# A change to a kernel

A Trainium2 kernel in raw Bass. Each change is traced through the code before it is run; then its result is given, and at the end why.

## The inputs

From the reference program:

~~~python
D_MODEL = 2048
BATCH = 1
SEQ = 256
DEPTH = 2
DEC_BATCH = 8
DEC_SEQ = 4
PAST_LEN = 2048
PAGE_SIZE = 128
N_MIXERS = 2
HEAD_SIZE = 64
N_HEADS = D_MODEL // HEAD_SIZE
DECAY_LORA = max(32, int(round(D_MODEL ** 0.5 * 1.8 / 32)) * 32)
AAA_LORA = max(32, int(round(D_MODEL ** 0.5 * 1.8 / 32)) * 32)
MV_LORA = max(32, int(round(D_MODEL ** 0.5 * 1.3 / 32)) * 32)
GATE_LORA = max(32, int(round(D_MODEL ** 0.8 * 0.6 / 32)) * 32)
GN_EPS = 64e-5
LN_EPS = 1e-5
POOL_WINDOWS = (2, 4, 8, 16)
POOL_GROUPS = len(POOL_WINDOWS)
POOL_GROUP_WIDTH = D_MODEL // POOL_GROUPS
POOL_BUF = max(POOL_WINDOWS) - 1
D_FF = int(math.ceil(8 * D_MODEL / 3 / 256)) * 256
ALPHA = (2 * DEPTH) ** 0.25
BETA = (8 * DEPTH) ** -0.25
N_RWKV = (DEPTH + N_MIXERS - 1) // N_MIXERS
N_POOL = DEPTH // N_MIXERS
kernel_name = "rwkv7_pool_interleaved_deepnorm_step"
_drawn_inputs = setup_inputs
def setup_inputs(seed: int = 0) -> dict:
    key = jax.random.key(seed)
    ks = iter(jax.random.split(key, 40))
    nrm = lambda shape, s: jax.random.normal(next(ks), shape, jnp.float32) * s
    D, H, N = D_MODEL, N_HEADS, HEAD_SIZE
    G, W = POOL_GROUPS, POOL_GROUP_WIDTH
    nv = max(N_RWKV - 1, 1)
    return {
        "x_prompt": nrm((BATCH, SEQ, D), 1.0),
        "x_sample": nrm((DEC_BATCH, DEC_SEQ, D), 1.0),
        "state_wkv": nrm((N_RWKV, DEC_BATCH, H, N, N), 0.3),
        "state_shift": nrm((N_RWKV, DEC_BATCH, D), 1.0),
        "state_pool": nrm((N_POOL, DEC_BATCH, POOL_BUF, D), 1.0),
        "ln_g": 1.0 + nrm((DEPTH, 2, D), 0.05),
        "ln_b": nrm((DEPTH, 2, D), 0.02),
        "rw_mu": jax.random.uniform(next(ks), (N_RWKV, 6, D), jnp.float32),
        "rw_wr": nrm((N_RWKV, D, D), D ** -0.5),
        "rw_wk": nrm((N_RWKV, D, D), D ** -0.5),
        "rw_wv": nrm((N_RWKV, D, D), D ** -0.5),
        "rw_wo": nrm((N_RWKV, D, D), D ** -0.5 * BETA),
        "rw_w0": jax.random.uniform(next(ks), (N_RWKV, D), jnp.float32, -3.0, 1.0),
        "rw_w1": nrm((N_RWKV, D, DECAY_LORA), D ** -0.5),
        "rw_w2": nrm((N_RWKV, DECAY_LORA, D), 0.1 * DECAY_LORA ** -0.5),
        "rw_a0": nrm((N_RWKV, D), 0.1),
        "rw_a1": nrm((N_RWKV, D, AAA_LORA), D ** -0.5),
        "rw_a2": nrm((N_RWKV, AAA_LORA, D), 0.3 * AAA_LORA ** -0.5),
        "rw_v0": nrm((nv, D), 0.1),
        "rw_v1": nrm((nv, D, MV_LORA), D ** -0.5),
        "rw_v2": nrm((nv, MV_LORA, D), 0.3 * MV_LORA ** -0.5),
        "rw_g1": nrm((N_RWKV, D, GATE_LORA), D ** -0.5),
        "rw_g2": nrm((N_RWKV, GATE_LORA, D), GATE_LORA ** -0.5),
        "rw_kk": 0.85 + nrm((N_RWKV, D), 0.05),
        "rw_ka": 1.0 + nrm((N_RWKV, D), 0.05),
        "rw_rk": nrm((N_RWKV, H, N), 0.1),
        "rw_gn_g": 1.0 + nrm((N_RWKV, D), 0.05),
        "rw_gn_b": nrm((N_RWKV, D), 0.02),
        "pool_w": nrm((N_POOL, G, W, W), W ** -0.5 * BETA),
        "pool_scale": 1.0 + nrm((N_POOL, D), 0.1),
        "ffn_w_in": nrm((DEPTH, D, 2 * D_FF), D ** -0.5),
        "ffn_w_down": nrm((DEPTH, D_FF, D), D_FF ** -0.5 * BETA),
    }
def setup_inputs(seed=0):
    import zlib
    import numpy as np
    out = dict(_drawn_inputs(seed))
    spreads = {}
    factors = {'rw_w1': 5.821, 'rw_w2': 5.273, 'rw_kk': 12.206, 'rw_gn_g': 5.953, 'rw_gn_b': 21.806}
    for name, (base, spread) in spreads.items():
        noise = np.random.default_rng([zlib.crc32(name.encode()), seed]).standard_normal(out[name].shape)
        drawn = base * np.exp(spread * noise) if base else spread * noise
        out[name] = jnp.asarray(drawn.astype(out[name].dtype))
    for name, factor in factors.items():
        out[name] = (out[name] * factor).astype(out[name].dtype)
    return out
~~~

## The kernel

This version passes the check below. Parts that the changes do not touch are left out, as marked.

~~~python
from contextlib import ExitStack
import numpy as np
import concourse.bass as bass
from concourse import mybir
F32 = mybir.dt.float32
F32R = mybir.dt.float32r
ACT = mybir.ActivationFunctionType
ALU = mybir.AluOpType
D = 2048
SEQ = 256
NSEQ, NSTEP = 8, 4
NS = NSEQ * NSTEP
T = SEQ + NS
HN = 64
H = D // HN
FF = 5632
P = 128
KC = D // P
# ... lines 19 to 28 left out
CH = 64
SLAB = dict(first=4, ffn0=24, pool=176, ffn1=180)
OUT = dict(first=0, o=20, ffn0=36, pool=156, ffn1=172)
FFN_SLABS, FFN_OUTS = 76, 60
# ... lines 33 to 41 left out
GATE, EARLY = 2, 3
UNITS = [("gate", u, 0) for u in range(6)] + [("early", m, a) for m in range(KC) for a in range(EARLY)]
UNITS += [("gate", u, 0) for u in (6, 7)] + [("late", m, 0) for m in range(KC)]
AHEAD, SLOTS = 3, 6
MU_ROW = dict(r=0, w=1, k=2, v=3, a=4, g=5)
PCOL = dict(w0=96, a0=112, k_k=128, k_a=144, r_k=160, gn_g=176, gn_b=192, scale=208, ln_g=256, ln_b=320)
def shape_constants():
# ... lines 49 to 62 left out
    half = lambda m: np.tile(m, (2, 1))
# ... lines 64 to 69 left out
    inv = np.ones((4, 16), np.float32)
    for g in range(4):
        w = 2 << g
        inv[g] = w / np.minimum(w, np.arange(16) + 1).astype(np.float32)
# ... lines 74 to 79 left out
    inv = np.concatenate([np.tile(inv.reshape(1, 64), (P, 1)), sel.reshape(P, 128)], 1)
    return perm, wkv, inv.astype(np.float32)
NW = P + 8 * CH + 64 + 8 + T + 1
class Chain:
    def __init__(self, eng, sem, per=0):
        self.eng, self.sem, self.per, self.i, self.n = eng, sem, per, 0, 0
    def turn(self, i):
# ... lines 87 to 92 left out
def build(nc, x_prompt, x_sample, state_wkv, state_shift, state_pool, ln_g, ln_b, rw_mu, rw_wr, rw_wk, rw_wv,
# ... lines 94 to 97 left out
    with ctx:
# ... lines 99 to 116 left out
        OMU = at("OMU", [P, 96], F32, after("PAR"))
        CP = at("CP", [P, 4 * P], F32, after("OMU"))
# ... lines 119 to 121 left out
        MH = [None, None]
        ML = [None, None]
        MH[0] = at("MH0", [P, KC, T], F32R, after("LHL"))
        ML[0] = at("ML0", [P, KC, T], F32R, after("MH0"))
        MH[1] = at("MH1", [P, KC, T], F32R, after("ML0"))
        ML[1] = at("ML1", [P, KC, T], F32R, after("MH1"))
        R = at("R", [P, KC, T], F32, after("ML1"))
        XX = at("XX", [P, KC, T], F32, after("R"))
        assert base + after("XX") <= nc.sbuf_usable_end, (base, after("XX"), nc.sbuf_usable_end)
        PR, PH, PL = [], [], []
# ... lines 132 to 156 left out
        TILES = dict(
            UT=[P, 2 * NS], K=[P, T], V=[P, T], SG=[P, T], A=[P, T], KK=[P, T], RKP=[P, T], BON=[P, T],
            S0N=[P, 4, P], S0T=[P, NSEQ, HN],
            AR=[P, 2, T], BK=[P, 2 * T],
            CS=[P, T], CSX=[P, T], PC=[P, T],
            TOK=[P, 2, 4, P], TS=[P, 3, HN],
# ... lines 163 to 169 stand in the diff
            pass
        pairs = []
        for b in range(2):
# ... lines 173 to 205 left out
        PS = [ctx.enter_context(nc.psum_tensor(f"PS{i}", [P, 512], F32)) for i in range(8)]
# ... lines 207 to 227 left out
        D0, D1 = PS[6], PS[7]
        def one(t, c):
            return t[:, bass.ds(c, 1), :].rearrange("p a t -> p (a t)")
        def chunk(z, i):
            return 2 * i + z.b
        def par(name, c):
            return PAR[:, bass.ds(PCOL[name] + c, 1)]
# ... lines 235 to 262 left out
        pc_used = sem("pc_used")
# ... lines 264 to 276 left out
        hid_self = sem("hid_self")
        stores = sem("stores")
# ... lines 279 to 293 stand in the diff
                self.sem, self.steps, self.n, self.at = sem(f"{name}_pair{b}"), steps, len(steps), 0
            def done(self, ins, step):
                assert self.steps[self.at % self.n] == step, (step, self.steps[self.at % self.n])
                self.at += 1
                ins.then_inc(self.sem, 1)
# ... lines 299 to 301 left out
        for b, z in enumerate(pairs):
            z.pe, z.dve, z.act = Steps("pe", PE_STEPS, b), Steps("dve", DVE_STEPS, b), Steps("act", ACT_STEPS, b)
            z.npe, z.ndve, z.nact = (Steps("norm_" + n, steps, b) for n, steps in NORM_STEPS.items())
            z.dpe, z.ddve, z.dact = (Steps("dense_" + n, DENSE_STEPS[n], b) for n in ("pe", "dve", "act"))
            z.s0in, z.stored, z.store_done = sem(f"s0in{b}"), sem(f"stored{b}"), sem(f"store_done{b}")
        xkept = sem("xkept")
        xback = sem("xback")
# ... lines 309 to 326 stand in the diff
            for letter in order:
                if letter == "U":
# ... lines 329 to 364 left out
        ln = {n: sem("ln_" + n) for n in ("x", "mean", "cen", "sq", "var", "sd", "rstd", "scaled", "done", "lo", "sum", "pairs")}
        HALVED = {0: 0, 2: KC}
        st = {n: sem("st_" + n) for n in ("x", "c", "cm", "fix", "shift", "sq", "tree", "all", "mean", "off", "cen", "d2", "var",
# ... lines 368 to 381 left out
        def _(sp):
# ... lines 383 to 406 left out
            def fetch(p):
                for j in range(PIECES):
                    slot = j % 3
                    sp.wait_ge(pc_lo, p * PIECES + (j + 1))
                    cs = bass.ds(p * P, P)
# ... lines 412 to 429 left out
            for e, (kind, m, a) in enumerate(UNITS):
# ... lines 431 to 433 left out
                else:
                    k0 = a if kind == "early" else EARLY
# ... lines 436 to 463 left out
            for q in range(4):
                cs = slice(q * 512, (q + 1) * 512)
# ... lines 466 to 572 left out
        def _(pe):
            def three(out, wh, wl, xh, xl, first, last):
                pe.matmul(out, wh, xh, start=first, stop=False)
                pe.matmul(out, wh, xl, start=False, stop=False)
                return pe.matmul(out, wl, xh, start=False, stop=last)
# ... lines 578 to 623 left out
            hr = [slice(0, HN), slice(HN, P)]
            def flat(t):
                return t.rearrange("p a b -> p (a b)")
            def await_step(steps, step, i, turn=0):
                value = steps.value(step, i, turn)
                if not isinstance(i, int):
                    value = pe.to_reg(value)
                    pe.wait_ge(const_in, 16)
                pe.wait_ge(steps.sem, value)
            def pair(z, p, i, part, done):
                PA, PB, PC = z.B
                blocks = [(t, h, r) for t in range(2) for h in range(2) for r in range(2)]
                def norm(step):
                    if done is None:
                        return
# ... lines 639 to 644 stand in the diff
                        z.npe.done(pe.matmul(PC[:, 0:T], HEADAVG, z.YT, start=True, stop=True), "var")
                if part == DENSE:
                    def ready(steps, step, turn=0):
                        await_step(steps, step, i, turn)
                    def arrived(j):
                        pe.wait_ge(pc_lo, p * PIECES + (j + 4))
                    other = pairs[1 - z.b]
                    ago = z.b - 1
                    def columns(bank, j, k0, xh, xl):
                        arrived(j)
                        slot = j % 3
                        for k in range(4):
# ... lines 657 to 681 stand in the diff
                        yield
                    yield
                    return
                if part == NORM:
# ... lines 686 to 699 left out
                def per_head(bank, col, lhs, rhs):
                    for q in hr:
                        x = rhs(q)
                        n = x.shape[1] * (x.shape[2] if len(x.shape) > 2 else 1)
                        ins = pe.matmul(bank[q, col:col + n], lhs(q), x, start=True, stop=True)
                    return ins
                if part == FRONT:
# ... lines 707 to 712 stand in the diff
                    yield
                    norm("var")
                    yield
                    await_step(z.ndve, "cen", i, -1)
                    await_step(z.nact, "var", i, -1)
                    await_step(z.act, "s0t", i)
                    await_step(z.dact, "v", i)
                    await_step(z.dve, "feats", i)
                    feats = [z.AR[:, 0, :], z.BF[:, :], z.BK[:, z.KF_AT:2 * T], z.V]
# ... lines 722 to 731 left out
                    await_step(z.act, "tok", i)
# ... lines 733 to 742 left out
                for lv in LEVELS[part]:
                    await_step(z.dve, f"turn{lv - 1}" if lv else "turn", i)
# ... lines 745 to 750 left out
                    if lv == 2:
                        await_step(z.act, "qt", i)
                        for b in range(NSEQ):
                            for h in range(2):
                                ins = pe.matmul(PA[hr[h], 320 + b * 8:320 + (b + 1) * 8], z.S0T[hr[h], b, :], z.WR[hr[h], b, :],
                                                start=True, stop=True)
                    if lv == 3:
                        await_step(z.dve, "uvx", i)
                        for h in range(2):
                            ins = pe.matmul(PA[hr[h], :], z.TS[hr[h], 1, :], z.UVX[hr[h], :, :],
                                            start=True, stop=True)
                    if lv == 4:
                        await_step(z.dve, "snw2", i)
                        for b in range(4):
                            ins = pe.transpose(PA[:, b * P:(b + 1) * P], z.UVX[:, 2 * b:2 * b + 2, :], IDN)
                    z.pe.done(ins, f"x{lv}")
                    yield
                    if lv == 0:
                        await_step(z.dve, "masks", i)
                    await_step(z.dve, f"x{lv}", i)
                    ins = blockwise(PB, 0, lambda q, u: z.XL[q, u, :], lambda q, u: z.TT[q, 1, u, :])
                    if lv == 0:
                        ins = per_head(PB, 256, lambda q: z.XL[q, 4, :], lambda q: z.TT[q, 1, 4, :])
                    if lv == 1:
                        await_step(z.act, "wr", i)
                        ins = per_head(PA, 224, lambda q: z.MVS[q, :], lambda q: z.TT[q, 1, 4, 0:NS])
                    if lv == 2:
                        ins = per_head(PA, 256, lambda q: z.UT[q, :], lambda q: CP[q, q])
                    if lv == 4:
                        ins = blockwise(PC, 256, lambda q, u: z.KA[q, u, :], lambda q, u: z.TOK[q, u // 2, 3, hr[u % 2]])
                    z.pe.done(ins, f"t{lv}")
                    yield
                if part == FRONT:
                    return
                await_step(z.act, "mv", i)
# ... lines 786 to 795 left out
                col = lambda t, r: slice(t * P + r * CH, t * P + (r + 1) * CH)
                def state(c):
                    t, rr = c // 2, hr[c % 2]
# ... lines 799 to 805 left out
                for t in range(2):
                    for h in range(2):
                        pe.matmul(PA[hr[h], t * P:(t + 1) * P], z.TOK[:, t, 3, hr[h]], z.KR[:, t, h, :], start=t == 0,
                                  stop=False)
                yield
                for c in range(1, 4):
# ... lines 812 to 834 stand in the diff
            weave("D" * PHASES[DENSE], pair, (0, 0, DENSE))
            pe.wait_ge(wkv_const, 16)
            def units():
                bank = [D0, D1]
                n = 0
                def take_output(n):
                    if n < 2:
                        pe.wait_ge(pairs[1].dact.sem, pairs[1].dact.value("v", KC // 2 - 1))
                    else:
                        pe.wait_ge(*evicted(n - 2))
                for e, (kind, m, a) in enumerate(UNITS):
                    pe.wait_ge(pc_lo, 3 + ALL + e + 1)
                    slot = e % SLOTS
                    if kind == "gate":
                        for c in range(2):
                            take_output(n)
                            for k in range(2):
                                cs = slice((2 * k + c) * P, (2 * k + c + 1) * P)
# ... lines 853 to 857 left out
                        ins.then_inc(pc_used, 1)
# ... lines 859 to 861 left out
                    k0 = 4 * (EARLY if kind == "late" else a)
                    if first:
                        take_output(n)
                    pe.wait_ge(ygl_ready, k0 + 4)
# ... lines 866 to 868 left out
                    ins.then_inc(pc_used, 1)
# ... lines 870 to 876 left out
            def layer_norm(k):
                if k == 2:
                    mean_of(range(13, KC))
                else:
                    pe.wait_ge(ln["x"], KC)
                    pe.matmul(PS[4][:, 0:T], AVG, SUM[:, :], start=True, stop=True).then_inc(ln["mean"], 1)
# ... lines 883 to 908 left out
            def ffn(layer, lnk):
                for g in range(2):
                    s0 = SLAB[f"ffn{layer}"] + g * FFN_SLABS
# ... lines 912 to 945 left out
                    def outputs(i, js):
                        for j in js:
# ... lines 948 to 951 left out
                            for k in range(HH2):
                                kk = (j % 2) * HH2 + k
# ... lines 954 to 1017 left out
        def _(act):
# ... lines 1019 to 1041 left out
            def low_rank(j, n, rows, f):
                act.wait_ge(slab_used, SLAB["first"] + 2 + n + 1)
                if j >= 2:
                    act.wait_ge(lhl_ready, j - 1)
                act.activation(R[0:rows, 14 + j % 2, :], PS[n % 4][0:rows, 0:T], f).then_inc(lh_ready, 1)
                act.wait_ge(lh_ready, j + 1)
                act.activation(LHH[0:rows, j, :], R[0:rows, 14 + j % 2, :], ACT.Copy).then_inc(lhh_ready, 1)
            def last_mix(c):
                if c % 4 == 0:
                    act.wait_ge(*place_given("v", c))
                act.activation(MIXV[:, c, :], X[:, c, 1:T + 1], ACT.Copy,
                               scale=OMU[:, MU_ROW["v"] * KC + c:MU_ROW["v"] * KC + c + 1]).then_inc(tm_ready, 1)
# ... lines 1054 to 1059 left out
            for n, name in enumerate(FIRST):
# ... lines 1061 to 1069 left out
                else:
# ... lines 1071 to 1079 left out
                    act.activation(R[:, c, :], PS[n % 4][:, 0:T], ACT.Copy).then_inc(out_free, 1)
            hr = [slice(0, HN), slice(HN, P)]
            def flat(t):
                return t.rearrange("p a b -> p (a b)")
            def unit_hi(e):
                if e < len(UNITS):
                    slot = e % SLOTS
                    act.wait_ge(*landed(e))
                    act.wait_ge(pc_used, free_after(e))
                    act.activation(PH[slot][:, :], PR[slot][:, :], ACT.Copy).then_inc(pc_hi, 1)
            def piece_hi(p, j):
# ... lines 1091 to 1094 left out
                slot, round = j % 3, j // 3
                per = 64 if slot == 1 else 48
                act.wait_ge(pc_landed[slot], p * per + ((16, 48, 64)[round] if slot == 1 else 16 * round + 16))
                act.wait_ge(pc_used, p * PIECES + (j + 1))
                rows, n = (DL, 2 * P) if j == 4 else (P, 512)
                act.activation(PH[slot][0:rows, 0:n], PR[slot][0:rows, 0:n], ACT.Copy).then_inc(pc_hi, 1)
            def pair(z, p, i, part, done):
                PA, PB, PC = z.B
                def await_step(steps, step, turn=0):
                    act.wait_ge(steps.sem, steps.value(step, i, turn))
                def norm(step):
                    if done is None:
                        return
                    if step == "sq":
                        act.wait_ge(z.ndve.sem, z.ndve.value("cen", done))
                        z.nact.done(act.activation(z.YT, one(R, chunk(z, done)), ACT.Square), "sq")
                    if step == "var":
                        act.wait_ge(z.npe.sem, z.npe.value("var", done))
                        z.nact.done(act.activation(z.YT, PC[:, 0:T], ACT.Copy, bias=GN_EPS), "var")
                    if step == "sd":
# ... lines 1115 to 1121 stand in the diff
                            await_step(z.dve, "feats", -1)
                            if not isinstance(i, int) or i:
                                act.wait_ge(z.ndve.sem, z.ndve.value("norm", i, -2))
# ... lines 1125 to 1140 stand in the diff
                        if ph in slots:
                            piece_hi(p, slots[ph])
                        yield
# ... lines 1144 to 1154 left out
                if part == FRONT:
                    await_step(z.dve, "csx")
# ... lines 1157 to 1162 left out
                    await_step(z.pe, "s0")
# ... lines 1164 to 1166 left out
                    await_step(z.pe, "tok")
# ... lines 1168 to 1175 left out
                for lv in LEVELS[part]:
                    if lv == 1:
                        await_step(z.pe, "x1")
                        act.activation(z.MVS[:, :], PA[:, 128:128 + HN], ACT.Copy)
                        act.activation(z.WR[:, :, 4:8], z.AR[:, 1, SEQ:T].rearrange("p (b t) -> p b t", b=NSEQ), ACT.Copy)
# ... lines 1181 to 1186 stand in the diff
                    yield
                    if lv == 1:
                        await_step(z.pe, "t1")
                        z.act.done(act.activation(z.QT[:, :], PA[:, 224:224 + NS], ACT.Copy), "qt")
# ... lines 1191 to 1197 left out
                for r in range(2):
                    act.activation(z.WT[:, :, r * CH:(r + 1) * CH],
                                   (PB, PC)[r][:, 0:128].rearrange("p (t s) -> p t s", t=2), ACT.Copy)
                act.activation(z.U[0:CH, 0, :], PA[0:CH, 0:P], ACT.Copy)
                z.act.done(act.activation(flat(z.Q[:, :, :]), PA[:, 0:256], ACT.Copy), "q")
# ... lines 1203 to 1211 stand in the diff
            piece_hi(0, 0)
            piece_hi(0, 1)
            begun = pair(pairs[0], 0, 0, DENSE, None)
# ... lines 1215 to 1224 left out
            def units():
                unit_hi(2)
                n = 0
                for e in range(len(UNITS) + 1):
                    unit_hi(e + AHEAD)
                    if e:
                        kind, m, a = UNITS[e - 1]
                        if kind == "gate":
                            for c in range(2 * m, 2 * m + 2):
                                act.wait_ge(yg_ready, c + 1)
                                act.activation(MH[0][:, c, :], R[:, c, :], ACT.Copy).then_inc(ygh_ready, 1)
                        if kind == "early" and a == EARLY - 1:
                            act.wait_ge(pc_used, 3 + ALL + e)
                            act.activation(OP[:, m, :], (D0, D1)[m % 2][:, 0:T], ACT.Copy).then_inc(early_ready, 1)
# ... lines 1239 to 1246 left out
            def third_hi(s0):
                act.wait_ge(raw_landed[2], 16 * (s0 // 4 + 1))
                if s0 == SLAB["ffn1"]:
                    act.wait_ge(pl["lo"], 4)
                act.activation(W3H[:, :], RAW[:, 2, :], ACT.Copy).then_inc(hi_ready, 1)
            def layer_norm(k):
                for q in range(4):
                    act.wait_ge(ln["cen"], 4 * (k // 2) + q + 1)
                    if q == 0:
                        act.activation(LNS[:, 1, 0:1], IDN[:, 0:1], ACT.Sqrt)
                    act.activation(SQ[:, 4 * q:4 * q + 4, :], X[:, 4 * q:4 * q + 4, 1:T + 1], ACT.Square)\
                       .then_inc(ln["sq"], 1)
                third_hi(SLAB["ffn0"] if k == 0 else SLAB["ffn1"])
                act.wait_ge(ln["var"], k // 2 + 1)
                act.activation(LNS[:, 0, :], PS[5][:, 0:T], ACT.Copy, bias=LN_EPS).then_inc(ln["sd"], 1)
# ... lines 1262 to 1269 left out
            def ffn(layer, n_after):
                for g in range(2):
                    s0 = SLAB[f"ffn{layer}"] + g * FFN_SLABS
# ... lines 1273 to 1387 left out
        def _(dve):
# ... lines 1389 to 1406 left out
            for c in range(KC):
# ... lines 1408 to 1413 left out
                if c % 4 == 3:
                    cs = slice(c - 3, c + 1)
# ... lines 1416 to 1435 left out
            def low_rank(j, rows):
                dve.wait_ge(lhh_ready, j + 1)
                dve.tensor_tensor(LHL[0:rows, j, :], R[0:rows, 14 + j % 2, :], LHH[0:rows, j, :].bitcast(F32),
                                  ALU.subtract).then_inc(lhl_ready, 1)
                dve.sem_inc(out_free, 1)
# ... lines 1441 to 1465 left out
            hr = [slice(0, HN), slice(HN, P)]
            def unit_lo(e):
                if e < len(UNITS):
                    slot = e % SLOTS
# ... lines 1470 to 1472 left out
            def piece_lo(p, j):
# ... lines 1474 to 1477 left out
                slot = j % 3
# ... lines 1479 to 1482 left out
            def pair(z, p, i, part, done):
                PA, PB, PC = z.B
                def await_step(steps, step, turn=0):
                    dve.wait_ge(steps.sem, steps.value(step, i, turn))
                def link(ins, step):
                    z.dve.done(ins, step)
                    await_step(z.dve, step)
                def norm(step):
                    if done is None:
                        return
                    c = chunk(z, done)
                    y = one(R, c)
                    def linked(ins, step):
                        z.ndve.done(ins, step)
                        dve.wait_ge(z.ndve.sem, z.ndve.value(step, done))
                    if step == "cen":
                        dve.wait_ge(z.npe.sem, z.npe.value("mean", done))
                        dve.wait_ge(z.dve.sem, z.dve.value("yout", done))
                        z.ndve.done(dve.tensor_tensor(y, y, PB[:, 0:T], ALU.subtract), "cen")
# ... lines 1502 to 1519 stand in the diff
                    return
                if part == NORM:
                    norm("cen")
# ... lines 1523 to 1534 left out
                if part == FRONT:
                    await_step(z.dact, "sg")
                    link(dve.tensor_tensor_scan(z.CS[:, :], NOTSTART, z.SG, 0.0, ALU.mult, ALU.add), "cs")
                    z.dve.done(dve.tensor_tensor(z.CSX[:, :], z.CS[:, :], z.SG, ALU.subtract), "csx")
                    norm("cen")
                    await_step(z.dact, "a")
                    link(dve.tensor_scalar(z.RKP, z.A, -1.0, par("k_a", p), ALU.add, ALU.mult), "kt")
                    link(dve.scalar_tensor_tensor(out=z.K, in0=z.RKP, scalar=1.0, in1=z.K, op0=ALU.add,
# ... lines 1543 to 1552 stand in the diff
                    dve.tensor_tensor(z.BF[:, :], z.BF[:, :], z.CS[:, :], ALU.mult)
# ... lines 1554 to 1559 stand in the diff
                        return (PA, PB)[h][:, 256 * f:256 * (f + 1)].rearrange("p (t n s) -> p t n s", t=2, n=2)[:, :, n, :]
                    def strict(to, f, h):
                        return dve.tensor_tensor(to[:, h:4:2, :], products(f, h, 0), bcast(M_CHUNK, 2), ALU.mult)
                    def diagonal(to, f, h):
                        four = [P, 2, 2, CH]
                        return dve.tensor_tensor(to[:, :, h, :].rearrange("p t (j s) -> p t j s", j=2),
                                                 products(f, h, 1).unsqueeze(2).broadcast_to(four),
                                                 M_INCL.rearrange("p (j s) -> p j s", j=2).unsqueeze(1).broadcast_to(four),
                                                 ALU.mult)
# ... lines 1569 to 1588 stand in the diff
                for lv in LEVELS[part]:
                    await_step(z.pe, f"x{lv}")
                    n = 4 if lv else 5
# ... lines 1592 to 1601 stand in the diff
                    if lv == 2:
                        z.dve.done(dve.tensor_tensor(z.TS[:, 2, :], PA[:, 256:256 + HN], z.TS[:, 2, :], ALU.add), "utc")
                    if lv == 3:
                        z.dve.done(dve.tensor_tensor(z.UVX[:, :, :], PA[:, :].rearrange("p (b v) -> p b v", b=NSEQ),
                                                     z.S0T[:, :, :], ALU.add), "snw")
                    if lv < 4:
                        await_step(z.dve, f"t{lv}")
                        z.dve.done(turned(4), f"turn{lv}")
                    if lv == 2:
                        await_step(z.dve, "utc")
# ... lines 1612 to 1624 left out
                await_step(z.pe, "s0c")
                z.dve.done(dve.tensor_scalar(z.ST[:, 1, :], PC[:, 384:384 + HN], z.PC[:, CH - 1:CH], None, ALU.mult),
                           "st0")
                yield
                for c in range(1, 4):
# ... lines 1630 to 1650 stand in the diff
                mu = PAR[:, MU_ROW["v"] * KC + c:MU_ROW["v"] * KC + c + 1]
                to = MIXV[:, c, :]
                dve.wait_ge(tm_ready, 4 + c + 1)
                dve.scalar_tensor_tensor(out=to[:, 0:SEQ], in0=X[:, c, 0:SEQ], scalar=mu, in1=to[:, 0:SEQ],
                                         op0=ALU.mult, op1=ALU.add)
                dve.scalar_tensor_tensor(out=to[:, SEQ:T], in0=XPS[:, c, :], scalar=mu, in1=to[:, SEQ:T],
                                         op0=ALU.mult, op1=ALU.add).then_inc(mt_ready, 1)
# ... lines 1658 to 1673 left out
            def units():
# ... lines 1675 to 1679 left out
                for e in range(len(UNITS) + 2):
# ... lines 1681 to 1685 left out
                    if 0 < e <= len(UNITS):
                        kind, m, a = UNITS[e - 1]
                        if kind == "gate":
                            for c in range(2 * m, 2 * m + 2):
                                z = pairs[c % 2]
                                dve.wait_ge(z.ndve.sem, z.ndve.value("done", c // 2))
                                if c % 2:
                                    dve.wait_ge(pc_used, 3 + ALL + e)
# ... lines 1694 to 1697 left out
                        if kind == "late":
                            dve.wait_ge(pc_used, 3 + ALL + e)
# ... lines 1700 to 1703 left out
                    if 0 <= b < 4:
                        cs = slice(4 * b, 4 * b + 4)
# ... lines 1706 to 1715 left out
                dve.wait_ge(z.ndve.sem, z.ndve.value("done", KC // 2 - 1))
# ... lines 1717 to 1771 left out
                    dve.tensor_tensor(four(q), four(q), every(CMS[:, 0, :]), ALU.subtract).then_inc(st["cen"], 1)
# ... lines 1773 to 1795 left out
            def ffn(layer, n_after):
                for g in range(2):
                    s0 = SLAB[f"ffn{layer}"] + g * FFN_SLABS
# ... lines 1799 to 1873 left out
            link = Chain(dve, pl["self"])
# ... lines 1875 to 1914 left out
                    dve.scalar_tensor_tensor(out=X[:, n, 1:T + 1], in0=PS[m][:, 0:T], scalar=par("scale", n),
                                             in1=X[:, n, 1:T + 1], op0=ALU.mult, op1=ALU.add).then_inc(out_free, 1)
# ... lines 1917 to 1969 left out
~~~

## The check

Each version is built for the chip and then run in the instruction-level simulator with its race detector on. The run must end, and the outputs must be finite and agree with the reference within bounds. A version can fail by a data race, a semaphore race, a deadlock, NaN or inf, wrong values, a read of memory that it has not written, or a refusal by the build. The simulator fills memory that was never written with NaN and refuses most reads of bytes that still belong to an earlier tile.

## Change 1, to the kernel above

~~~diff
--- before.py
+++ after.py
@@ -163,7 +163,7 @@
             RB=[P, 2, 2, P], KA=[P, 4, CH], KR=[P, 2, 2, P], LT=[P, 5, CH],
             TT=[P, 2, 5, CH], XL=[P, 5, CH],
             WR=[P, NSEQ, 8], QT=[P, NS], MVS=[P, HN], YS=[P, NS],
-            ST=[P, 2, HN], SPD=[P, HN], SOP=[P, HN])
+            ST=[P, 4, HN], SPD=[P, HN], SOP=[P, HN])
         SHARED = dict(MV=("BK", 4 * T, [P, 4, HN]), WT=("CS", 0, [P, 2, P]), Q=("CSX", 0, [P, 4, HN]),
                       U=("BK", 0, [P, 2, P]), UVX=("S0N", 0, [P, NSEQ, HN]), SOS=("S0N", 0, [P, 4, P]))
         class Tiles:
@@ -279,15 +279,15 @@
         final_stores = sem("final_stores")
         levels = [f"{n}{lv}" for lv in range(5) for n in ("x", "t")]
         later = [f"{n}{c}" for c in range(1, 4) for n in ("u", "s")]
-        PE_STEPS = (["s0", "tok", "prod"] + levels + ["q", "s0c"] + later + ["y"])
-        DVE_STEPS = (["cs", "csx", "kt", "kt2", "bfa", "rkp", "feats", "sm", "tit", "ti", "turn", "masks"]
+        PE_STEPS = (["s0", "tok", "prod"] + levels + ["q", "s0c"] + later + ["y", "fin"])
+        DVE_STEPS = (["cs", "csx", "kt", "kt2", "bfa", "feats", "rkp", "sm", "tit", "ti", "turn", "masks"]
                      + ["x0", "t0", "turn0", "x1", "t1", "turn1", "x2", "t2", "utc", "turn2", "uvx"]
                      + ["x3", "t3", "snw", "turn3", "snw2", "x4", "t4", "bonv", "st0"]
-                     + [f"{n}{c}" for c in range(1, 4) for n in ("spd", "u", "st")]
-                     + ["yr", "yout"])
-        ACT_STEPS = ["decays", "s0t", "tok", "wr", "qt", "sos", "mv", "q", "sop"]
-        DENSE_STEPS = dict(pe=["w", "kn"], act=["k", "kk", "sq", "sg", "a", "root", "v"], dve=["inv", "unit"])
-        NORM_STEPS = dict(pe=["mean", "var"], dve=["cen", "rstd", "norm", "scale", "done"], act=["sq", "var", "sd"])
+                     + [f"{n}{c}" for c in range(1, 4) for n in ("u", "st")]
+                     + ["yout"])
+        ACT_STEPS = ["decays", "s0t", "tok", "wr", "qt", "ys", "sos", "mv", "q", "spd1", "spd2", "spd3", "yr", "sop"]
+        DENSE_STEPS = dict(pe=["w", "kn"], act=["k", "kk", "sq", "sg", "a", "root", "v"], dve=["inv0", "inv1", "unit"])
+        NORM_STEPS = dict(pe=["mean", "var"], dve=["cen", "rstd", "norm", "done"], act=["sq", "var", "sd"])
         class Steps:
             def __init__(self, name, steps, b):
                 assert len(set(steps)) == len(steps)
@@ -309,18 +309,18 @@
         XKEEP = nc.dram_tensor("x_keep", [P, KC, T], F32, kind="Internal").ap()
         FRONT, BACK, NORM, DENSE = 0, 1, 2, 3
         LEVELS = [range(3), range(3, 5)]
-        PHASES = [11, 13, 5, 11]
-        ORDER = {"pe": "FDBDFBFDBFDBFDDFBDBFBDBFBFBDBFBDBDF", "dve": "FBFDFDBDBDFBDFFBDBFBBDFBDBDFBDFDBBF",
-                 "act": "FBFBDDFDDFDBBFDBDFBFBDBDFBFBFDDFBBB"}
+        PHASES = [11, 13, 5, 12]
+        ORDER = {"pe": "FDBDFBFDBFBDFFBDFBDFBDFBDFBDFBDBBDBD", "dve": "FBFDFDBDBDFBFFFBDFBDFBDFBDDFBDFBBBDBD",
+                 "act": "FBDFBDFDBFBDDFFBFBFDBFBDDFBDFBDBBBDD"}
         TAIL = {"pe": ("UFUBBUUFUBFUUFBUBFUBUUFUUFBUFUBUBUUFUBUUBUUBUFBUFU",
                        "BNUNBBBNBBNBBUNBUBUBBB",
                        "UNUUUUNUUNNN"),
-                "dve": ("UUFBUUUBFUBUFUUBFBFUFUBUUFUBFUBUUUUFBBUUBUUBFUUUFB",
-                       "NBBBBUNUBNBNBBNBBBBBU",
-                       "UUUUUNUUNNNUUUUUUN"),
-                "act": ("UUFUUBUBFUUFUUBBBUBFUFBUUBUBFUUFUFUUBUBUFUUFUFUUBUB",
-                       "NBUBUBNBBBNBNUBBUUBNBBUB",
-                       "NUUUNUUUUNUNN")}
+                "dve": ("UUFBUUUBFUBUFUUBFFBFUFUBUUFUBFUBUUUUFBBUUBUUBFUUUFB",
+                        "NBBBBUNUBNBNBBNBBBBBU",
+                        "UUUUUNUUNNNUUUUUUN"),
+                "act": ("UUFUUBUBFUUFUUBBBUBFUFUBUUBUBFUUFUFUUBUBUUFUUFUFUUBUB",
+                        "NBUBUBNBBBNBNUBBUUBNBBUB",
+                        "NUUUNUUUUNUNN")}
         def weave(order, program, *parts, units=None):
             running = {"FBND"[part]: program(pairs[b], 2 * i + b, i, part, normed[0] if normed else None)
                        for b, i, part, *normed in parts}
@@ -639,6 +639,7 @@
                     y = one(R, chunk(z, done))
                     if step == "mean":
                         await_step(z.dve, "yout", done)
+                        await_step(z.act, "yr", done)
                         z.npe.done(pe.matmul(PB[:, 0:T], HEADAVG, y, start=True, stop=True), "mean")
                     if step == "var":
                         await_step(z.nact, "sq", done)
@@ -657,25 +658,37 @@
                             ins = three(bank[:, 0:T], PH[slot][:, k * P:(k + 1) * P], PL[slot][:, k * P:(k + 1) * P],
                                         xh[:, k0 + k, :], xl[:, k0 + k, :], k0 + k == 0, k0 + k == KC - 1)
                         ins.then_inc(pc_used, 1)
+                    def half(bank, j, k0, part, xh, xl):
+                        if part == 0:
+                            arrived(j)
+                        slot = j % 3
+                        for k in (2 * part, 2 * part + 1):
+                            ins = three(bank[:, 0:T], PH[slot][:, k * P:(k + 1) * P], PL[slot][:, k * P:(k + 1) * P],
+                                        xh[:, k0 + k, :], xl[:, k0 + k, :], k0 + k == 0, k0 + k == KC - 1)
+                        if part == 1:
+                            ins.then_inc(pc_used, 1)
                     def low_rank(bank, n):
                         return three(bank[:, 0:T], PH[1][0:DL, n * P:(n + 1) * P], PL[1][0:DL, n * P:(n + 1) * P],
                                      LHH[0:DL, n, :], LHL[0:DL, n, :], True, True)
                     ready(other.dact, "root", ago)
                     for j in range(4):
                         columns(D0, j, 4 * j, MH[1], ML[1])
+                        if j == 3:
+                            ready(other.dact, "v", ago)
+                            arrived(4)
+                            z.dpe.done(low_rank(D1, 0), "w")
                         yield
-                    ready(other.dact, "v", ago)
-                    arrived(4)
-                    z.dpe.done(low_rank(D1, 0), "w")
-                    yield
                     ready(z.dact, "sq")
                     low_rank(D0, 1).then_inc(pc_used, 1)
-                    yield
                     ready(z.dact, "sg")
                     if isinstance(p, int) and p == 0:
                         pe.wait_ge(mixlo_ready, MIXED)
-                    for j in range(5, 9):
-                        columns(D1, j, 4 * (j - 5), MH[0], ML[0])
+                    columns(D1, 5, 0, MH[0], ML[0])
+                    yield
+                    for j in range(6, 9):
+                        half(D1, j, 4 * (j - 5), 0, MH[0], ML[0])
+                        yield
+                        half(D1, j, 4 * (j - 5), 1, MH[0], ML[0])
                         if j == 6:
                             ready(z.dact, "a")
                             z.dpe.done(pe.matmul(D0[:, 0:T], HEADS, z.YT, start=True, stop=True), "kn")
@@ -707,6 +720,7 @@
                     norm("mean")
                     pe.wait_ge(z.s0in, 64 * i + 64)
                     await_step(z.dve, "yout", i, -1)
+                    await_step(z.act, "yr", i, -1)
                     for b in range(4):
                         ins = pe.transpose(PA[:, b * P:(b + 1) * P], z.S0N[:, b, :], IDN)
                     z.pe.done(ins, "s0")
@@ -812,23 +826,26 @@
                     t, rr = c // 2, hr[c % 2]
                     await_step(z.dve, f"st{c - 1}", i)
                     for h in range(2):
-                        ins = pe.matmul((PB, PC)[h][rr, 448:512], z.WT[hr[h], t, rr], z.ST[hr[h], c % 2, :],
+                        ins = pe.matmul((PB, PC)[h][rr, 448:512], z.WT[hr[h], t, rr], z.ST[hr[h], c, :],
                                         start=True, stop=True)
                     z.pe.done(ins, f"u{c}")
-                    for h in range(2):
-                        pe.matmul(PA[hr[h], col(t, c % 2)], z.ST[hr[h], c % 2, :],
-                                  z.AR[hr[h], 1, c * CH:(c + 1) * CH], start=False, stop=False)
+                    if c == 3:
+                        for d in range(1, 4):
+                            for h in range(2):
+                                pe.matmul(PA[hr[h], col(d // 2, d % 2)], z.ST[hr[h], d, :],
+                                          z.AR[hr[h], 1, d * CH:(d + 1) * CH], start=False, stop=False)
                     yield
                     await_step(z.dve, f"u{c}", i)
                     z.pe.done(state(c), f"s{c}")
                     if c == 3:
                         for t in range(2):
                             for h in range(2):
-                                pe.matmul(PA[hr[h], t * P:(t + 1) * P], z.U[:, t, hr[h]], z.RB[:, t, h, :],
-                                          start=False, stop=t == 1)
+                                ins = pe.matmul(PA[hr[h], t * P:(t + 1) * P], z.U[:, t, hr[h]], z.RB[:, t, h, :],
+                                                start=False, stop=t == 1)
+                        z.pe.done(ins, "y")
                     yield
                 await_step(z.dve, "st3", i)
-                z.pe.done(per_head(PC, 128, lambda q: z.ST[q, 0, :], lambda q: CP[q, q]), "y")
+                z.pe.done(per_head(PC, 128, lambda q: z.ST[q, 0, :], lambda q: CP[q, q]), "fin")
                 yield
             pe.wait_ge(lhl_ready, 4)
             pe.wait_ge(out_free, 4 + len(FIRST))
@@ -1115,7 +1132,7 @@
                         act.wait_ge(z.nact.sem, z.nact.value("var", done))
                         z.nact.done(act.activation(z.YT, z.YT, ACT.Sqrt), "sd")
                 if part == DENSE:
-                    slots = {0: 2, 1: 3, 2: 4, 3: 5, 4: 6, 6: 7, 7: 8, 8: 9, 9: 10}
+                    slots = {0: 2, 1: 3, 2: 4, 3: 5, 4: 6, 5: 7, 7: 8, 9: 9, 11: 10}
                     for ph in range(PHASES[DENSE]):
                         if ph == 4:
                             act.wait_ge(pc_used, p * PIECES + 7)
@@ -1125,16 +1142,15 @@
                             z.dact.done(act.activation(z.K, D0[:, 0:T], ACT.Copy), "k")
                             z.dact.done(act.activation(z.KK, D0[:, 0:T], ACT.Copy, scale=par("k_k", p)), "kk")
                             z.dact.done(act.activation(z.YT, D0[:, 0:T], ACT.Square, scale=par("k_k", p)), "sq")
-                        if ph == 5:
                             await_step(z.dpe, "w")
                             z.dact.done(act.activation(z.SG, D1[:, 0:T], ACT.Sigmoid, bias=par("w0", p)), "sg")
-                        if ph == 6:
+                        if ph == 5:
                             act.wait_ge(pc_used, p * PIECES + 8)
                             z.dact.done(act.activation(z.A, D0[:, 0:T], ACT.Sigmoid, bias=par("a0", p)), "a")
-                        if ph == 8:
+                        if ph == 7:
                             await_step(z.dpe, "kn")
                             z.dact.done(act.activation(z.YT, D0[:, 0:T], ACT.Sqrt), "root")
-                        if ph == 10:
+                        if ph == 11:
                             act.wait_ge(pc_used, p * PIECES + 12)
                             await_step(z.dve, "bonv", -1)
                             z.dact.done(act.activation(z.V, D1[:, 0:T], ACT.Copy), "v")
@@ -1181,6 +1197,11 @@
                         z.act.done(act.activation(z.WR[:, :, 0:4],
                                                   PA[:, 192:192 + NS].rearrange("p (b t) -> p b t", b=NSEQ),
                                                   ACT.Copy), "wr")
+                    if lv == 2:
+                        await_step(z.dve, "x2")
+                        z.act.done(act.activation(z.YS[:, :].rearrange("p (b t) -> p b t", b=NSEQ),
+                                                  PA[:, 320:384].rearrange("p (b n) -> p b n", b=NSEQ)[:, :, 4:8],
+                                                  ACT.Copy), "ys")
                     if lv == 4:
                         await_step(z.pe, "x4")
                         z.act.done(act.activation(flat(z.SOS[:, :, :]), PA[:, :], ACT.Copy), "sos")
@@ -1203,9 +1224,14 @@
                 yield
                 yield
                 for c in range(1, 4):
-                    yield
-                    yield
-                await_step(z.pe, "y")
+                    await_step(z.dve, f"st{c - 1}")
+                    z.act.done(act.activation(z.SPD[:, :], z.ST[:, c, :], ACT.Copy,
+                                              scale=z.PC[:, (c + 1) * CH - 1:(c + 1) * CH]), f"spd{c}")
+                    yield
+                    yield
+                await_step(z.dve, "yout")
+                z.act.done(act.activation(one(R, p)[:, 0:SEQ], PA[:, 0:SEQ], ACT.Copy), "yr")
+                await_step(z.pe, "fin")
                 act.wait_ge(z.store_done, i + 1)
                 z.act.done(act.activation(z.SOP[:, :], PC[:, 128:128 + HN], ACT.Copy), "sop")
                 yield
@@ -1502,18 +1528,21 @@
                     if step == "rest":
                         dve.wait_ge(z.nact.sem, z.nact.value("sd", done))
                         linked(dve.reciprocal(z.YT, z.YT), "rstd")
-                        linked(dve.tensor_tensor(y, y, z.YT, ALU.mult), "norm")
-                        linked(dve.tensor_scalar(y, y, par("gn_g", c), par("gn_b", c), ALU.mult, ALU.add), "scale")
-                        z.ndve.done(dve.tensor_tensor(y, y, z.BON, ALU.add), "done")
+                        linked(dve.scalar_tensor_tensor(out=y, in0=y, scalar=par("gn_g", c), in1=z.YT, op0=ALU.mult,
+                                                        op1=ALU.mult), "norm")
+                        z.ndve.done(dve.scalar_tensor_tensor(out=y, in0=y, scalar=par("gn_b", c), in1=z.BON, op0=ALU.add,
+                                                             op1=ALU.add), "done")
                 if part == DENSE:
-                    slots = {0: 2, 1: 3, 2: 4, 3: 5, 4: 6, 6: 7, 7: 8, 8: 9, 9: 10}
+                    slots = {0: 2, 1: 3, 2: 4, 3: 5, 4: 6, 5: 7, 7: 8, 10: 9, 11: 10}
                     for ph in range(PHASES[DENSE]):
                         if ph in slots:
                             piece_lo(p, slots[ph])
+                        if ph == 8:
+                            await_step(z.dact, "root")
+                            z.ddve.done(dve.reciprocal(z.YT[:, 0:T // 2], z.YT[:, 0:T // 2]), "inv0")
                         if ph == 9:
-                            await_step(z.dact, "root")
-                            z.ddve.done(dve.reciprocal(z.YT, z.YT), "inv")
-                            await_step(z.ddve, "inv")
+                            z.ddve.done(dve.reciprocal(z.YT[:, T // 2:T], z.YT[:, T // 2:T]), "inv1")
+                            await_step(z.ddve, "inv1")
                             z.ddve.done(dve.scalar_tensor_tensor(out=z.KK, in0=z.YT, scalar=1e12, in1=z.KK, op0=ALU.min,
                                                                  op1=ALU.mult), "unit")
                         yield
@@ -1543,10 +1572,9 @@
                                                   op1=ALU.mult), "kt2")
                     await_step(z.ddve, "unit")
                     z.dve.done(dve.tensor_tensor(z.BF[:, :], z.KK, z.A, ALU.mult), "bfa")
-                    link(dve.scalar_tensor_tensor(out=z.RKP, in0=one(R, p), scalar=par("r_k", p), in1=z.K,
-                                                  op0=ALU.mult, op1=ALU.mult), "rkp")
                     yield
                     await_step(z.act, "decays")
+                    await_step(z.dve, "bfa")
                     dve.scalar_tensor_tensor(out=z.AR[:, 0, :], in0=z.KK, scalar=-1.0, in1=z.CSX[:, :], op0=ALU.mult,
                                              op1=ALU.mult)
                     dve.tensor_tensor(z.AR[:, 1, :], one(R, p), z.PC[:, :], ALU.mult)
@@ -1554,6 +1582,8 @@
                     dve.tensor_tensor(z.BK[:, T:T + NS], z.K[:, SEQ:T], z.CS[:, SEQ:T], ALU.mult)
                     z.dve.done(dve.tensor_tensor(z.BK[:, z.KF_AT:2 * T], z.K[:, 0:SEQ], z.CS[:, 0:SEQ], ALU.mult), "feats")
                     yield
+                    z.dve.done(dve.scalar_tensor_tensor(out=z.RKP, in0=one(R, p), scalar=par("r_k", p), in1=z.K,
+                                                        op0=ALU.mult, op1=ALU.mult), "rkp")
                     yield
                     await_step(z.pe, "prod")
                     def products(f, h, n):
@@ -1569,20 +1599,19 @@
                     strict(z.LT, 0, 0)
                     strict(z.LT, 0, 1)
                     z.dve.done(dve.tensor_tensor(z.LT[:, 4, :], PC[:, 0:64], MS_PROD, ALU.mult), "sm")
-                    strict(z.KA, 1, 0)
                     await_step(z.dve, "sm")
                     z.dve.done(dve.tensor_tensor(z.TT[:, 1, :, :], z.LT[:, :, :], bcast(M_ONE, 5), ALU.mult), "tit")
-                    strict(z.KA, 1, 1)
+                    strict(z.KA, 1, 0)
                     await_step(z.dve, "tit")
                     z.dve.done(dve.tensor_tensor(z.TT[:, 1, :, :], z.TT[:, 1, :, :], bcast(IDC, 5), ALU.add), "ti")
-                    diagonal(z.RB, 0, 0)
+                    strict(z.KA, 1, 1)
                     await_step(z.dve, "ti")
                     z.dve.done(turned(5), "turn")
+                    yield
+                    diagonal(z.RB, 0, 0)
                     diagonal(z.RB, 0, 1)
                     diagonal(z.KR, 1, 0)
                     z.dve.done(diagonal(z.KR, 1, 1), "masks")
-                    yield
-                    norm("rest")
                     yield
                 was = PA[:, 320:384].rearrange("p (b n) -> p b n", b=NSEQ)
                 seqs = lambda t: t.rearrange("p (b t) -> p b t", b=NSEQ)
@@ -1592,10 +1621,12 @@
                     if lv == 2:
                         await_step(z.act, "qt")
                         dve.tensor_tensor(seqs(z.UT[:, 0:NS]), was[:, :, 0:4], seqs(z.QT[:, :]), ALU.add)
-                        dve.tensor_copy(seqs(z.YS[:, :]), was[:, :, 4:8])
                     z.dve.done(dve.tensor_tensor(z.XL[:, 0:n, :], PC[:, 0:n * CH].rearrange("p (u t) -> p u t", u=n),
                                                  bcast(M_LEVEL[lv], n), ALU.mult), f"x{lv}")
                     yield
+                    if lv == 0:
+                        norm("rest")
+                        yield
                     await_step(z.pe, f"t{lv}")
                     transposed = z.TT[:, 1, 0:n, :].rearrange("p u t -> p (u t)")
                     z.dve.done(dve.tensor_tensor(transposed, PB[:, 0:n * CH], transposed, ALU.add), f"t{lv}")
@@ -1630,21 +1661,19 @@
                     t, r = c // 2, c % 2
                     rr = hr[r]
                     end = z.PC[:, (c + 1) * CH - 1:(c + 1) * CH]
-                    await_step(z.dve, f"st{c - 1}")
-                    z.dve.done(dve.tensor_scalar(z.SPD[:, :], z.ST[:, r, :], end, None, ALU.mult), f"spd{c}")
                     await_step(z.pe, f"u{c}")
                     for h in range(2):
                         ins = dve.tensor_tensor(z.U[rr, t, hr[h]], (PB, PC)[h][rr, 448:512], z.Q[rr, 2 * t + h, :], ALU.add)
                     z.dve.done(ins, f"u{c}")
                     yield
                     await_step(z.pe, f"s{c}")
-                    await_step(z.dve, f"spd{c}")
-                    z.dve.done(dve.scalar_tensor_tensor(out=z.ST[:, (c + 1) % 2, :], in0=PC[:, 384:384 + HN],
+                    await_step(z.act, f"spd{c}")
+                    z.dve.done(dve.scalar_tensor_tensor(out=z.ST[:, (c + 1) % 4, :], in0=PC[:, 384:384 + HN],
                                                         scalar=end, in1=z.SPD[:, :], op0=ALU.mult, op1=ALU.add),
                                f"st{c}")
                     yield
                 await_step(z.pe, "y")
-                z.dve.done(dve.tensor_scalar(one(R, p)[:, 0:SEQ], PA[:, 0:256], 1.0, None, ALU.mult), "yr")
+                await_step(z.act, "ys")
                 z.dve.done(dve.tensor_tensor(one(R, p)[:, SEQ:T], PA[:, 256:256 + NS], z.YS[:, :], ALU.add), "yout")
                 yield
             def last_mix(c):
~~~

### Trace

1. Hunks in order.
- TILES: `ST` goes from [P,2,HN] to [P,4,HN], +512 bytes a partition for each pair.
- Steps lists: PE gains "fin"; DVE moves "rkp" behind "feats" and drops spd1..3 and "yr"; ACT gains "ys", spd1..3 and "yr"; "inv" splits into inv0/inv1; norm's "scale" goes.
- PHASES[DENSE] goes from 11 to 12; ORDER and TAIL strings change.
- PE: waits on "yr" before the mean and "s0"; DENSE is cut into halves; BACK defers the ST products to c == 3, with "y" before "fin".
- ACT: DENSE phases are renumbered; new "ys" (PA to YS), "spd" (ST to SPD) and "yr" (PA to R).
- DVE: norm's tail is fused; the reciprocal is halved; rkp moves; mask order changes; norm("rest") moves behind x0; the YS copy, SPD and "yr" are removed.

2. Letter counts. PE ORDER holds 11 F, 12 D, 13 B. PE DENSE yields: 4 (j=0..3), 1 after piece 5, 2 each for j=6..8, 1 at the end, so 12. ACT ORDER has 11 F, 12 D, 13 B; its DENSE loops over PHASES[DENSE] = 12. DVE ORDER has 12 F, 12 D, 13 B, and its FRONT gained one yield under `if lv == 0`. The first DVE tail string also has 12 F. The counts agree. The weave's treatment of leftover U is in left-out lines.

3. Step order against the asserts. DVE runs feats, rkp, sm, tit, ti, turn, masks, x0, which is the new list. BACK runs u1, st1, u2, st2, u3, st3, yout. PE runs u3, s3, y, fin. ACT runs qt (lv 1, second half), ys (lv 2), sos at lv 4, then spd1..3, yr, sop. No assert trips on printed lines.

4. ST indices. "st0" writes ST[:,1]; st1, st2, st3 write (c+1)%4 = 2, 3, 0. PE's u_c and ACT's spd_c read slot c; "fin" reads slot 0. At c == 3 the products for d=1..3 run after the st2 wait, and st1 and st0 carry lower counts of that semaphore. Next turn's st0 overwrites slot 1, whose readers are finished: DVE waited spd1 and "y". This holds.

5. SPD between ACT and DVE. Does spd2 overwrite SPD before st1 has read it? ACT waits `st{c - 1}` = st1 first, and st1 is its reader. The `scale=` column of PC has the form that OMU's column already has in `last_mix`. Closed.

6. rkp behind feats. Can DENSE of the next turn overwrite K first? ACT waits for feats at turn -1 and for the norm at turn -2. From i=2 the norm wait covers it: norm("rest") follows "sm", whose wait value counts rkp. For i=1 the norm wait is for a turn that does not exist. The DENSE chain (`ago`, and V waiting for bonv) places that DENSE beside the same pair's BACK, after its FRONT on ACT, and ACT's FRONT at lv 1 waits pe "x1", which waited for "turn1". The weave calls themselves are left out. RKP's reader on PE is also in left-out lines, so only a doubt remains there.

7. Norm. (y*g)*rstd followed by (y+b)+BON equals the old three instructions. BON is rewritten only at bonv, in BACK, after norm("rest") in FRONT. The halved reciprocal covers 0:144 and 144:288; waiting for inv1 also counts inv0. Sound.

8. "yr" and "yout". Both read bank PA. ACT waits for "yout" before reading PA[:,0:256], so DVE and ACT do not meet in that bank. PE's next write there, the "s0" transposes, waits for yout and yr of turn -1. The mean also waits for yr. Ordered.

9. "ys". Before, DVE issued `dve.tensor_copy(seqs(z.YS[:, :]), was[:, :, 4:8])` ahead of the instruction that raises x2, so anything waiting for x2 came after that read of PA. Now ACT does it:
`await_step(z.dve, "x2")` and then an activation reading `PA[:, 320:384]`, raising "ys".
Does anything hold PE off PA while this read runs? PE at lv == 2, after `z.pe.done(ins, "x2")`:
`await_step(z.dve, f"x{lv}", i)`, then `blockwise(PB, 0, ...)`, then `per_head(PA, 256, lambda q: z.UT[q, :], lambda q: CP[q, q])`.
Between the x2 wait and the PA write every line is printed, and there is no wait for "ys". Both engines are released by the same DVE increment. PE then writes PA columns 256:320 on all 128 partitions (both halves of hr) while ACT may be reading columns 320:384 of the same 2 KiB bank. The Trainium skill's PSUM page says two engines on one bank and quadrant at once collide, even on disjoint columns, with wrong data for the reader; nothing arbitrates.

10. Is the pair ordered indirectly? PE would need an ACT increment made after "ys", or ACT would have to wait for PE's t2 or a later PE step. ACT waits only for x2. The sole wait for "ys" in the diff is DVE's, just before "yout", and old left-out lines cannot name a step that did not exist. The blockwise into PB delays PE a little but is no order.

11. Later accesses to the same bank. DVE's "utc" reads `PA[:, 256:256 + HN]` after pe t2, again with no wait for "ys". At lv 3 PE writes all of `PA[hr[h], :]` after "turn2" and "uvx", overwriting columns 320:384 that "ys" reads; the printed waits there name only DVE steps. So overlapping bytes lack a direct order too, though ACT work of the other pair might order that one by chance.

12. Space. The ST growth is 1 KiB for both pairs; the total cannot be formed, as the layout lines are left out. No new operand breaks an engine rule: ACT reads PSUM and writes fp32 SBUF.

13. Weighing. The certain fault is the missing order between ACT's "ys" read and PE's lv-2 write into bank PA, met in the first FRONT. The unseen rkp reader and the unseen weave are only possible faults, and a deadlock from the new orders was not shown. The forecast is a data race, reported as a PSUM conflict on PA between ACT and PE.

Verdict before the run: it fails with a data race (chance of passing: 5 in 100).

### Result

The version failed with a data race.

~~~text
PsumBankConflict: PSUM bank conflict (core 0): PE WRITE(PS0) and the earlier Activation READ(PS0) both use PSUM bank 0, partitions 0-31, and nothing orders them: the earlier instruction is Activation instruction #216 and engine PE is only synchronized with Activation instructions through #215.
Prior Instruction I-14574 : ACT Activation wait:S[dve_pair0]>=58 out=[dt.float32@YS_0_117_set:[[32, 128], [1, 32]]] in=[dt.float32@PS0_set+324:[[512, 128], [8, 8], [1, 4]], 0, 1, 0] func=ActivationFunctionType.Copy  update:S[act_pair0]++1
Current Instruction I-2809 :  PE Matmult out=[dt.float32@PS0_set+256:[[512, 64], [1, 64]]] in=[dt.float32@CP_56_set:[[512, 64], [1, 64]], dt.float32@UT_0_91_set:[[64, 64], [1, 64]]] start_tensor_calc=True stop_tensor_calc=True tile_size=(64, 64) tile_position=(0, 0) 
~~~

## Trying a fix

Step 9 found this fault: Activation #216 is "ys", its wait >=58 on dve_pair0 is for "x2", and it reads YS's columns at PS0+324. The PE write at PS0+256 is the lv 2 product of UT, ordered with Activation only through #215. PE must wait for "ys".

~~~diff
--- before.py
+++ after.py
@@ -790,4 +790,5 @@
                         ins = per_head(PA, 224, lambda q: z.MVS[q, :], lambda q: z.TT[q, 1, 4, 0:NS])
                     if lv == 2:
+                        await_step(z.act, "ys", i)
                         ins = per_head(PA, 256, lambda q: z.UT[q, :], lambda q: CP[q, q])
                     if lv == 4:
~~~

PE now enters bank PA at lv 2 only after the ACT read; "utc" and the lv 3 matmuls inherit that order through "t2". The new risk is a deadlock: in ORDER, ACT reaches "ys" at its tenth F, after eight D and eight B, while PE waits at its eleventh F, after nine of each, so no circle shows. The first TAIL strings also agree. Left-out waits and one more register value remain as smaller risks. Chance of passing: 87 in 100.

The patched version deadlocked.

~~~text
DeadlockException: Deadlock detected!
simulate(): machine quiescent with 10 timeline(s) still parked — deadlock:
  Core 0: PE waits for ACT, ACT waits for PE.
  The program has branches, so an instruction said to be still to come may never run.
  Core 0: PE is stuck at I-8674 (Matmult, kernel.py:643): act_pair0 (Sem158) is 124 and must be >= 125. ACT I-15981 (Activation, kernel.py:1234) would add 1, but comes 3 instructions after I-15976, where ACT is stuck; 1 more instruction would add to it.
  Core 0: ACT is stuck at I-15976 (Activation, kernel.py:1265): pc_used (Sem139) is 173 and must be >= 174. PE I-8688 (Matmult, kernel.py:577) would add 1, but comes 13 instructions after I-8674, where PE is stuck; 45 more instructions would add to it.
[cut]
~~~

### A second try, on top of the first

The first fault is gone; a deadlock that it hid now shows. PE at the mean needs act_pair0 125, which is "yr" of i = 7: 14 steps a turn, 13th step, one turn of offset. ACT needs pc_used 174 = 3 + 144 + 27, the use of UNITS[26]. PE's first TAIL string has 26 U and the second begins "BNU", so the mean precedes the 27th U. ACT's changed first string puts 28 U before its twelfth B, 29 before "yr". The surplus also carries on: ACT's 31st U, before its third B of the second string, needs PE's 30th, which stands behind PE's tenth B. PE stops earlier, at the norm's "var", which waits for ACT's "sq". ACT must therefore lose two U. The late ones go; the earlier ones stay, since the ACT waits for "st1" and x2 likely need the piece copies ahead of DVE's U.

~~~diff
--- before.py
+++ after.py
@@ -319,5 +319,5 @@
                         "NBBBBUNUBNBNBBNBBBBBU",
                         "UUUUUNUUNNNUUUUUUN"),
-                "act": ("UUFUUBUBFUUFUUBBBUBFUFUBUUBUBFUUFUFUUBUBUUFUUFUFUUBUB",
+                "act": ("UUFUUBUBFUUFUUBBBUBFUFUBUUBUBFUUFUFUUBUBUFUUFUFUBUB",
                         "NBUBUBNBBBNBNUBBUUBNBBUB",
                         "NUUUNUUUUNUNN")}
~~~

ACT keeps 11 F and 13 B but reaches "yr" after 27 U, whose early copies need only units that PE has used. In the second string the 28th U follows the mean, the 31st comes behind the ninth B, and "yr" of the other pair follows the 33rd, which PE's 30 allow. The risks are left-out waits of DVE's units on ACT's copies, how surplus U are drained, and a later fault still hidden. Chance of passing: 77 in 100.

The patched version passed the check.

The run confirms both edits: PE's wait for "ys" before its product, and ACT's shorter order ahead of "yr". The first try's "PE now enters bank PA at lv 2 only after the ACT read" holds for the UT product alone: PE's lv 2 matmuls from column 320 on still come before "x2" and are what "ys" reads. It cures both faults; the version was not run on a chip. PE gives up the overlap of its UT product with the "ys" read, and ACT's first tail string loses two U. The first forecast's "The first TAIL strings also agree" held for the F order of "ys", not for the U order of "yr". That DVE's U need the earlier copies was a guess, which no run tested alone.

## Why change 1 failed

The deciding rule, in the message and in the Trainium skill's PSUM page, is bank by quadrant, even for disjoint columns. By that page a chip overlapping the two raises `PSUM_COLLISION` and the reader gets wrong data. Chip: not run.

Before the change DVE made the YS copy ahead of raising x2, so PE's wait for x2 also ordered its write behind that read of PA.

The second fault follows another rule: each engine runs its woven parts in one order, so a new wait between two parts joins everything woven before the awaited step to everything woven after the waiting one. The change made "yr" an ACT step that PE's mean needs. Before, the mean waited for DVE's "yout" alone, and ACT's U ahead of its last B could wait for a later unit of PE without closing a circle there.

A Steps threshold is counted one turn ahead: eight turns of 14 steps end at 112, yet the mean waits for 125. So the 58 is x2 of pair 0's first turn.

The trace in hindsight. Step 9 decided the first fault, and step 10 rightly excluded an indirect order. Step 13's "met in the first FRONT" agrees with the offset of one turn.

Of step 11's two further gaps, the "utc" read of PA is real in the failing version. In the patched version the "utc" read and the lv 3 overwrite both come after "t2", which PE raises behind its wait for "ys".

Step 2 counted F, D and B and left U to left-out weave lines. The second fault lay there: the printed strings give the U ahead of "yr" on ACT and ahead of the mean on PE, and the two had to be compared. Step 8 added the mean's wait for "yr" as a matter of order only.

Step 6 names the wrong step: PE's "x1" waits for "turn0", by `f"turn{lv - 1}"`, not for "turn1". The argument survives, since "turn0" also stands behind rkp. The step left a doubt over an unseen RKP reader. The patched version keeps rkp's new place, so the simulator accepts it.

To carry over. When a PSUM read moves to another engine and keeps the old step as its trigger, list everything else that step releases, and check that each later access by another engine to the same bank and quadrant, whatever its columns, is ordered after the new read, for example by a wait on the reader's own step or through another step that stands behind such a wait. For each new wait across engines, also compare what the woven orders put ahead of both ends, every letter included.
